# A change to a kernel

A Trainium2 kernel in Tile. Each change is traced through the code before it is run; then its result is given, and at the end why.

## The inputs

From the reference program:

~~~python
D_MODEL = 1024
BATCH = 1
SEQ = 256
DEPTH = 1
MEM_LEN = 256
DA_HEADS = 8
DA_DK = D_MODEL // (2 * DA_HEADS)
DA_DV = 2 * DA_DK
Q_BLOCK = 128
RET_HEADS = 4
RET_DV = D_MODEL // RET_HEADS
RET_DK = RET_DV // 2
RET_CHUNK = 128
MEM_HEADS = 4
MEM_DH = D_MODEL // MEM_HEADS
N_BRANCH = 3
BRANCH_W = D_MODEL
N_GROUPS = 4
EXPERTS_PER_GROUP = 4
N_EXPERTS = N_GROUPS * EXPERTS_PER_GROUP
EXPERT_TOPK = 2
D_FF_EXPERT = D_MODEL // 2
DEEPNORM_ALPHA = (2.0 * DEPTH) ** 0.25
DEEPNORM_BETA = (8.0 * DEPTH) ** -0.25
EPS = 1e-5
SPLIT_SIZES = (DA_HEADS * 2 * DA_DK, DA_HEADS * 2 * DA_DK, DA_HEADS * DA_DV,
               RET_HEADS * RET_DK, RET_HEADS * RET_DK, RET_HEADS * RET_DV, RET_HEADS * RET_DV,
               MEM_HEADS * MEM_DH, N_BRANCH * D_MODEL)
SPLIT_POINTS = tuple(int(v) for v in np.cumsum(SPLIT_SIZES)[:-1])
IN_WIDTH = int(sum(SPLIT_SIZES))
VALUE_SLOTS = (2, 5)
kernel_name = 'hybrid_diffattn_retention_memxattn_hmoe_deepnorm'
~~~

The reference program's inputs, by name, type and shape:

~~~text
x: float32 [1, 256, 1024]
mem: float32 [1, 256, 1024]
w_in: float32 [1, 1024, 10240]
b_gate: float32 [1, 3072]
w_mem_kv: float32 [1, 1024, 2048]
da_lambda: float32 [1, 4, 64]
da_norm_g: float32 [1, 128]
ret_gn_g: float32 [1, 1024]
ret_gn_b: float32 [1, 1024]
w_branch: float32 [1, 3, 1024, 1024]
w_o: float32 [1, 1024, 1024]
ln1_g: float32 [1, 1024]
ln1_b: float32 [1, 1024]
w_rg: float32 [1, 1024, 4]
b_rg: float32 [1, 4]
w_re: float32 [1, 1024, 16]
b_re: float32 [1, 16]
w1: float32 [1, 16, 1024, 512]
w3: float32 [1, 16, 1024, 512]
w2: float32 [1, 16, 512, 1024]
ln2_g: float32 [1, 1024]
ln2_b: float32 [1, 1024]
~~~

## The kernel

This version passes the check below. Parts that the changes do not touch are left out, as marked.

~~~python
import math
from contextlib import ExitStack
import concourse.bass as bass
import concourse.tile as tile
from concourse import mybir
from concourse._compat import with_exitstack
from concourse.masks import make_identity
F32 = mybir.dt.float32
F32R = mybir.dt.float32r
BF16 = mybir.dt.bfloat16
I32 = mybir.dt.int32
AF = mybir.ActivationFunctionType
OP = mybir.AluOpType
AX = mybir.AxisListType
PSUM = bass.MemoryType.PSUM
T, D = 256, 1024
KC = D // 128
NT = T // 128
ALPHA = 2.0 ** 0.25
EPS = 1e-5
LAM0 = 0.2
DA_H, RET_H, MEM_H = 8, 4, 4
NE = 16
FF = 512
SLOTS = 64
BIG = 1e30
RAW_BUFS = 16
HL_BUFS = 4
MEM_AT = (0, 1, 1, 2, 3, 5, 6, 7)
DA_AT = (0, 1, 2, 3, 5, 6, 7, 8, 10)
RET_AT = (0, 2, 4, 6)
DQ_AT = (0, 1)
DK_AT = (0, 2)
FINE = 7
ORDER = "uuxddudud"
ORDER_END = "uuxuuddxdd"
ORDER_LAST = "ddddx"
WARM = (5, 8, 19)
FALLBACK = True
def order(e):
    return ORDER if e + 2 < NE else ORDER_END if e + 1 < NE else ORDER_LAST
class Weights:
    def __init__(self, nc, pools, tiles, plain=(), fine=0):
        self.nc = nc
        self.raw_p, self.region = pools
# ... lines 46 to 53 left out
        self.done = 0
        self.lent = {}
    def load(self, where=None, parts=1, before=None):
# ... lines 57 to 61 left out
        if where is None:
            t = self.raw_p.tile([128, 2, 512], F32, name="raw")
# ... lines 64 to 67 left out
        rows, cols = src.shape[1:]
# ... lines 69 to 79 left out
    def lend(self, where, n=2):
        self.lent[where] = self.region(where, [128, 2 * n, 512], name="lraw")
        for h in range(n):
            self.load((where, h))
    def take_back(self, where):
        del self.lent[where]
    def free(self, j):
        del self.raw[j]
        self.load(self.where[j])
    def copy(self, limit):
        while self.copied < self.n and len(self.hl) < limit and self.copied in self.raw:
            j = self.copied
            self.copied += 1
            if j in self.plain:
                continue
            self.hl[j] = self.pair(j)
            self.nc.scalar.copy(self.hl[j][0], self.raw[j])
    def pair(self, j):
        return tuple(self.region(f"{n}{j % HL_BUFS}", [128, 2, 512], F32R, name=n) for n in ("hi", "lo"))
    def rest(self, count):
        while self.ready < self.copied and count > 0:
            j = self.ready
            self.ready += 1
            if j in self.plain:
                continue
            count -= 1
            hi, lo = self.hl[j]
            self.nc.vector.tensor_sub(lo, self.raw[j], hi)
            self.free(j)
    def split_row(self, kk, cols=512):
        j = self.copied
        if kk == 0:
            self.hl[j] = self.pair(j)
        hi, lo = self.hl[j]
        for c in range(0, 512, cols):
            cs = slice(c, c + cols)
            self.nc.scalar.copy(hi[:, kk, cs], self.raw[j][:, kk, cs])
            self.nc.vector.tensor_sub(lo[:, kk, cs], self.raw[j][:, kk, cs], hi[:, kk, cs])
        if kk == 1:
            self.copied = self.ready = j + 1
            self.free(j)
    def fill(self, limit):
        self.rest(self.n)
        while True:
            c = self.copied
            self.copy(min(limit, len(self.hl) + 1))
            self.rest(self.n)
            if self.copied == c:
                return
    def parts(self, j):
        return (self.raw[j],) if j in self.plain else self.hl[j]
    def used(self, j):
        self.done = j + 1
        if j in self.plain:
            self.free(j)
        else:
            del self.hl[j]
class Halves:
    def __init__(self, tiles):
        self.tiles = tiles
    def __getitem__(self, at):
        return self.tiles[at[1]][at[:1] + at[2:]]
def row_tiles(w):
    v = w.rearrange("(k p) n -> p k n", p=128)
    return [((lambda t: t), v[:, i:i + 2, :]) for i in range(0, v.shape[1], 2)]
def down_tiles(w2):
    v = w2.rearrange("(k p) n -> p k n", p=128)
    return [((lambda t: t.rearrange("p (k m) n -> p k (m n)", m=2)), v[:, i:i + 1, :]) for i in range(4)]
@with_exitstack
def tile_block(
    ctx: ExitStack,
    tc: tile.TileContext,
    xT: bass.AP,
    memT: bass.AP,
    x: bass.AP,
    w_in: bass.AP,
    w_mem_kv: bass.AP,
    cols: bass.AP,
    da_lambda: bass.AP,
    w_branch: bass.AP,
    w_o: bass.AP,
    ln: bass.AP,
    w_r: bass.AP,
    b_r: bass.AP,
    w1: bass.AP,
    w3: bass.AP,
    w2: bass.AP,
    out: bass.AP,
):
    nc = tc.nc
    ctx.enter_context(tc.manual_schedule())
    consts = ctx.enter_context(tc.tile_pool(name="consts", bufs=1))
    reg = ctx.enter_context(tc.tile_pool(name="reg", bufs=1))
    raw_p = ctx.enter_context(tc.tile_pool(name="rawp", bufs=RAW_BUFS))
    small = ctx.enter_context(tc.tile_pool(name="small", bufs=2))
    psum = ctx.enter_context(tc.tile_pool(name="psum", bufs=4, space=PSUM))
    def region(i, shape, dt=F32, name="r"):
        return reg.tile(shape, dt, name=f"{name}_{i}", tag=f"R{i}")
    def region5(shape, dt=F32, name="r"):
        return Halves([region(i, shape, dt, name) for i in ("5a", "5b")])
    scratch = reg.tile([128, 768], F32, name="scratch")
    pairs = region("A", [128, 2, 2, 256], name="pairs")
    wide = region("D", [128, 2, 384], name="wide")
    stage = ExitStack()
    banks = {"mm": psum, "sd": stage.enter_context(tc.tile_pool(name="psum_side", bufs=4, space=PSUM))}
    def bank(tag, shape, i=None):
        t = banks[tag].tile([128, 512], F32, name=tag, tag=tag if i is None else f"{tag}{i}")
        if shape is None:
            return t
        a, b = shape
        return t.rearrange("p (a b) -> p a b", a=a)
# ... lines 191 to 194 left out
    def block(w, c0):
        return row_tiles(w[:, c0:c0 + 512])
    def add(kind, g, src, c0):
        names.append((kind, g))
        tiles.extend(block(src, c0))
# ... lines 200 to 203 left out
    for i in range(2):
        add("dq", i, win, 512 * i)
        add("dk", i, win, 1024 + 512 * i)
        add("dv", i, win, 2048 + 512 * i)
    add("rq", 0, win, 3072)
    add("rk", 0, win, 3584)
    for i in range(2):
        add("rv", i, win, 4096 + 512 * i)
    for n in (2, 0, 1):
        if n == 1:
# ... lines 214 to 220 left out
    wo_r = block(w_o[0], 512)
    tiles += wo_l[:2] + wo_r[:2] + wo_l[2:] + wo_r[2:]
    ups = [[t for both in zip(block(w1[0, e], 0), block(w3[0, e], 0)) for t in both] for e in range(NE)]
    downs = [down_tiles(w2[0, e]) for e in range(NE)]
    nsplit = len(tiles)
    tiles += ups[0]
    for e in range(NE):
        todo = {"d": list(downs[e]), "u": list(ups[e + 1]) if e + 1 < NE else []}
        for c in order(e):
            for _ in range({"u": 2, "d": 1, "x": 0}[c]):
                tiles.append(todo[c].pop(0))
    W = Weights(nc, (raw_p, region), tiles, range(nsplit, len(tiles)), FINE)
    cols_t = consts.tile([128, 24 + 8 + 8 + 1 + 16], F32, name="cols_t")
    mraw = [raw_p.tile([128, KC // 2, T], F32, name="raw") for _ in range(2)]
    mv_ = memT.rearrange("(k p) t -> p k t", p=128)
    for i in range(2):
        W.load(parts=3 - i, before=lambda k: nc.sync.dma_start(mraw[0][:, 2 * i + k], mv_[:, 2 * i + k]))
    for k in range(0, 4, 2):
        nc.sync.dma_start(mraw[1][:, k:k + 2], mv_[:, 4 + k:6 + k])
    for _ in range(6):
        W.load()
    xraw = [raw_p.tile([128, KC // 2, T], F32, name="raw") for _ in range(2)]
    xv = xT.rearrange("(k p) t -> p k t", p=128)
    for i in range(2):
        nc.sync.dma_start(xraw[i], xv[:, 4 * i:4 * i + 4])
    nc.sync.dma_start(cols_t, cols)
    lam_t = scratch[:, 0:256].rearrange("p (a b) -> p a b", a=4)
    nc.sync.dma_start(lam_t, bass.AP(tensor=da_lambda.tensor, offset=da_lambda.offset, ap=[[0, 128], [1, 256]]))
    for _ in range(RAW_BUFS - 12):
        W.load()
    def split_to(hi, lo, src, step):
        n = src.shape[1]
        for k in range(0, n, step):
            nc.scalar.copy(hi[:, k:k + step], src[:, k:k + step])
            nc.vector.tensor_sub(lo[:, k:k + step], src[:, k:k + step], hi[:, k:k + step])
    junk = consts.tile([128, 128], F32, name="junk")
    nc.gpsimd.memset(junk, 1.0)
    nc.scalar.activation(junk[:, 0:1], junk[:, 0:1], AF.Exp)
    mh = region(2, [128, KC, T], F32R, "mh")
    ml = region(3, [128, KC, T], F32R, "ml")
    for k in range(4):
        split_to(mh[:, k:k + 1], ml[:, k:k + 1], mraw[0][:, k:k + 1], 1)
# ... lines 263 to 269 left out
    ident = consts.tile([128, 128], F32, name="ident")
    make_identity(nc, ident)
    dist = reg.tile([128, 384], F32, name="dist", tag="dist")
# ... lines 273 to 280 left out
    decay = reg.tile([128, RET_H, 256], F32, name="decay", tag="sel")
    for h in range(RET_H):
        nc.scalar.activation(decay[:, h, :], rel, AF.Exp, scale=math.log(1.0 - 2.0 ** (-5.0 - h)))
    before = consts.tile([128, 128], BF16, name="before")
# ... lines 285 to 287 left out
    ones = consts.tile([128, 128], BF16, name="ones")
    nc.gpsimd.memset(ones, 1.0)
    lower = consts.tile([128, 4, 4], F32, name="lower")
# ... lines 291 to 293 left out
    mhalf = consts.tile([128, 2], F32, name="mhalf")
    nc.gpsimd.memset(mhalf, -0.5)
    slot1 = consts.tile([128, SLOTS], F32, name="slot1")
    nc.gpsimd.iota(slot1, pattern=[[1, SLOTS]], base=1, channel_multiplier=0, allow_small_or_imprecise_dtypes=True)
    neglam = consts.tile([128, 1], F32, name="neglam")
    def late_inputs():
        for i in range(2):
            split_to(xh[:, 4 * i:4 * i + 4], xl[:, 4 * i:4 * i + 4], xraw[i], 2)
            W.load()
        lprod = scratch[:, 256:384].rearrange("p (a b) -> p a b", a=2)
        nc.vector.tensor_mul(lprod, lam_t[:, 0:4:2, :], lam_t[:, 1:4:2, :])
        lsum = small.tile([128, 2], F32, name="lsum", bufs=1)
        nc.vector.reduce_sum(lsum, lprod, axis=AX.X)
        lexp = small.tile([128, 2], F32, name="lexp", bufs=1)
        nc.scalar.activation(lexp, lsum, AF.Exp)
        nc.vector.tensor_sub(neglam, lexp[:, 1:2], lexp[:, 0:1])
        nc.vector.tensor_scalar(neglam, neglam, -LAM0, None, op0=OP.add)
    mm = {}
    def stationary(j, first, hi, lo, ah, al, k0):
        if first:
            mm[j // 4] = [bank("mm", (2, 256)) for _ in range(2)]
        for kk in range(2):
            k = k0 + kk
            for c in range(4):
                p = mm[j // 4][c // 2][:, c % 2, :]
                cs = slice(c * 128, c * 128 + 128)
                for i, (w, a) in enumerate(((hi, ah), (hi, al), (lo, ah))):
                    nc.tensor.matmul(p, w[:, kk, cs], a[:, k, :], start=(k == 0 and i == 0 and c % 2 == 0),
                                     stop=(k == KC - 1 and i == 2), skip_group_check=True)
    def moving(j, first, hi, lo, ah, al, k0):
        if first:
            mm[j // 4] = [bank("mm", None) for _ in range(2)]
        for kk in range(2):
            k = k0 + kk
            for t in range(NT):
                p = mm[j // 4][t]
                ts = slice(t * 128, t * 128 + 128)
                for i, (w, a) in enumerate(((hi, ah), (lo, ah), (hi, al))):
                    nc.tensor.matmul(p, a[:, k, ts], w[:, kk, :], start=(k == 0 and i == 0),
                                     stop=(k == KC - 1 and i == 2))
    R = {}
    for key, h, l in (("mk", 4, 9), ("mq", 6, 10)):
        R[key] = region(h, [128, KC, T], F32R, key), region(l, [128, KC, T], F32R, key + "l")
    R["mv"] = region5([128, D], F32R, "mv"), region(8, [128, NT, D], F32R, "mvl")
    def copy_out(dst, src, scale, eng):
        if eng == 0:
            nc.scalar.activation(dst, src, AF.Copy, scale=scale)
        elif scale == 1.0:
            nc.vector.tensor_copy(dst, src)
        else:
            nc.vector.tensor_scalar(dst, src, scale, None, op0=OP.mult)
    def evac_T(key, g, banks, scale):
        for i, p in enumerate(banks):
            c = 4 * g + 2 * i
            copy_out(R[key][:, c:c + 2, :], p, scale, i)
    def split_out(dst, k, cs, p, scale=1.0):
        hi, lo = (d[:, k, cs] for d in dst)
        nc.scalar.activation(hi, p, AF.Copy, scale=scale)
        if scale == 1.0:
            nc.vector.tensor_sub(lo, p, hi)
        else:
            nc.vector.scalar_tensor_tensor(lo, p, scale, hi, op0=OP.mult, op1=OP.subtract)
    halves = (slice(0, 64), slice(64, 128))
    def da_queries(q, hs, p):
        for c in range(2):
            a = halves[c]
            nc.scalar.activation(q[a, c, hs], p[a], AF.Copy, scale=64.0 ** -0.5)
        for c in range(2):
            a, b = halves[c], halves[1 - c]
            nc.vector.scalar_tensor_tensor(q[b, c, hs], p[a], 64.0 ** -0.5, q[a, c, hs], op0=OP.mult, op1=OP.subtract)
    def da_keys(k, hs, low, p):
        for c in range(2):
            a, b = halves[c], halves[1 - c]
            nc.scalar.copy(k[a, c, hs], p[a])
            nc.gpsimd.tensor_copy(k[b, c, hs], k[a, c, hs])
        for c in range(2):
            a = halves[c]
            nc.vector.tensor_sub(low[a], p[a], k[a, c, hs])
    def evac_rows(key, g, banks):
        for t, p in enumerate(banks):
            copy_out(R[key][:, t, 512 * g:512 * g + 512], p, 1.0, t)
    def evac(kind, g, banks):
        if kind in ("mk", "mq"):
# ... lines 377 to 379 left out
        elif kind in ("mv", "rv"):
# ... lines 381 to 384 left out
        elif kind == "rq":
            evac_T(kind, g, banks, 1.0)
        elif kind == "dq":
            R[kind, g] = region(2 + 2 * g, [128, 2, 4, T], F32R, "dq")
            for i, p in enumerate(banks):
                at(slot[kind, g] + 3 + DQ_AT[i], da_queries, R[kind, g], slice(2 * i, 2 * i + 2), p)
        elif kind == "dk":
            R[kind, g] = region5([128, 4, T], F32R, "dk") if g else region(3, [128, 2, 4, T], F32R, "dk")
            if g == 0:
                R["dkl"] = region(9, [128, DA_H, T], F32R, "dkl")
            for i, p in enumerate(banks):
                c = 4 * g + 2 * i
                at(slot[kind, g] + 3 + DK_AT[i], da_keys, R[kind, g], slice(2 * i, 2 * i + 2),
                   R["dkl"][:, c:c + 2, :], p)
        elif kind == "rk":
            evac_T(kind, g, banks, 128.0 ** -0.5)
        elif kind == "dv":
            if g == 0:
                R["dv"] = region(8, [128, NT, D], name="dv")
            evac_rows(kind, g, banks)
        elif kind == "rg":
            sg = region("B", [128, 2, 2, 256], name="sig")
            for i, p in enumerate(banks):
                c = 4 * g + 2 * i
                s = sg[:, i]
                nc.scalar.activation(s, p, AF.Sigmoid)
                nc.vector.tensor_mul(s, s, p)
                nc.vector.tensor_mul(R["yr"][:, c:c + 2, :], s, R["yr"][:, c:c + 2, :])
        elif kind[0] == "g":
            n = int(kind[1])
            if g == 0:
                R["gate"] = region(4, [128, KC, T], name="gate")
            for i in range(4):
                c = 4 * g + i
                nc.scalar.activation(R["gate"][:, c, :], banks[i // 2][:, i % 2, :], AF.Sigmoid,
                                     bias=cols_t[:, 8 * n + c:8 * n + c + 1])
        elif kind[0] == "b":
            n = int(kind[1])
            sg = None if n == 2 else region("B", [128, 2, 2, 256], name="sig")
            for i, p in enumerate(banks):
                c = slice(4 * g + 2 * i, 4 * g + 2 * i + 2)
                if n == 2:
                    nc.vector.tensor_mul(R["merged"][:, c, :], R["gate"][:, c, :], p)
                else:
                    s = sg[:, i]
                    nc.vector.tensor_mul(s, R["gate"][:, c, :], p)
                    nc.vector.tensor_add(R["merged"][:, c, :], R["merged"][:, c, :], s)
                if n == 1:
                    nc.scalar.copy(R["oh"][:, c, :], R["merged"][:, c, :])
                    nc.vector.tensor_sub(R["ol"][:, c, :], R["merged"][:, c, :], R["oh"][:, c, :])
    side = {}
    def at(slot, f, *a):
        side.setdefault(slot, []).append((f, a))
    def rsqrt_eps(dst, src, scale=1.0):
        nc.vector.tensor_scalar(dst, src, scale, EPS, op0=OP.mult, op1=OP.add)
        nc.gpsimd.tensor_tensor(dst, dst, mhalf[:, 0:dst.shape[1]], op=OP.pow)
    M = {}
    def products(p, pairs):
        n = len(pairs)
        for i, ((ah, al), (bh, bl)) in enumerate(pairs):
            nc.tensor.matmul(p, ah, bh, start=(i == 0), stop=False)
            nc.tensor.matmul(p, ah, bl, start=False, stop=False)
            nc.tensor.matmul(p, al, bh, start=False, stop=(i + 1 == n))
    def mem_scores(h, t):
        if t == 0:
            M[h, "s"] = bank("sd", (2, 256))
        products(M[h, "s"][:, t, :], [([q[:, 2 * h + i, t * 128:t * 128 + 128] for q in R["mq"]],
                                       [k[:, 2 * h + i, :] for k in R["mk"]]) for i in range(2)])
    def mem_max(h):
        s = M[h, "s"]
        st = M[h, "st"] = small.tile([128, 4, 2], F32, name="mst")
        nc.vector.reduce_max(st[:, 0, :], s, axis=AX.X)
        nc.vector.tensor_scalar(st[:, 1, :], st[:, 0, :], -1.0, None, op0=OP.mult)
    def mem_exp(h):
        s, st = M.pop((h, "s")), M[h, "st"]
        p = M[h, "p"] = pairs[:, h % 2]
        for t in range(NT):
            nc.scalar.activation(p[:, t, :], s[:, t, :], AF.Exp, bias=st[:, 1, t:t + 1], accum_out=st[:, 2, t:t + 1])
    def mem_norm(h):
        p, st = M[h, "p"], M.pop((h, "st"))
        nc.vector.reciprocal(st[:, 3, :], st[:, 2, :])
        for t in range(NT):
            nc.vector.tensor_scalar(p[:, t, :], p[:, t, :], st[:, 3, t:t + 1], None, op0=OP.mult)
    def mem_transpose(h):
        p = M.pop((h, "p"))
        b = bank("sd", (2, 256))
        for m in range(2):
            for t in range(NT):
                nc.tensor.transpose(b[:, m, t * 128:t * 128 + 128], p[:, t, m * 128:m * 128 + 128], ident)
        t = region("B", [128, 2, 2, 256], F32R, "mpT")
        pT = M[h, "pT"] = [t[:, i] for i in range(2)]
        nc.scalar.copy(pT[0], b)
        nc.vector.tensor_sub(pT[1], b, pT[0])
    def mem_av(h, e):
        if e == 0:
            M[h, "y"] = bank("sd", (2, 256))
        c = 256 * h + 128 * e
        products(M[h, "y"][:, e, :], [([v[:, m, c:c + 128] for v in R["mv"]], [p[:, m, :] for p in M[h, "pT"]])
                                      for m in range(2)])
        if e == 1:
            y = M.pop((h, "y"))
            if h == 0:
                R["ym"] = region(7, [128, KC, T], name="ym")
            nc.vector.tensor_copy(R["ym"][:, 2 * h:2 * h + 2, :], y)
    A = {}
# ... lines 490 to 509 left out
    def da_max(h):
        z = A[h, "z"]
        st = A[h, "st"] = small.tile([128, 4, 4], F32, name="dst")
        nc.vector.reduce_max(st[:, 0, 0:2], z[:, :, 0:256], axis=AX.X)
        nc.vector.reduce_max(st[:, 0, 2:4], z[:, :, 256:384], axis=AX.X)
        nc.vector.tensor_scalar(st[:, 1, :], st[:, 0, :], -1.0, None, op0=OP.mult)
    def da_exp(h):
        z, st = A[h, "z"], A[h, "st"]
        for i in range(4):
            ks = slice(0, 256) if i < 2 else slice(256, 384)
            nc.scalar.activation(z[:, i % 2, ks], z[:, i % 2, ks], AF.Exp, bias=st[:, 1, i:i + 1],
                                 accum_out=st[:, 2, i:i + 1])
    def da_combine(h):
        z, st = A.pop((h, "z")), A.pop((h, "st"))
        nc.vector.reciprocal(st[:, 3, :], st[:, 2, :])
        nc.vector.tensor_scalar(st[:, 0, 0:4:2], st[:, 3, 1:4:2], neglam, None, op0=OP.mult)
        a = wide[:, h % 2]
        for t, ks in ((0, slice(0, 256)), (1, slice(256, 384))):
            nc.vector.tensor_scalar(a[:, ks], z[:, 1, ks], st[:, 0, 2 * t:2 * t + 1], None, op0=OP.mult)
            nc.vector.scalar_tensor_tensor(a[:, ks], z[:, 0, ks], st[:, 3, 2 * t:2 * t + 1], a[:, ks],
                                           op0=OP.mult, op1=OP.add)
        A[h, "a"] = a
    def da_transpose(h):
        a = A.pop((h, "a"))
        b = bank("sd", None)
        for i in range(3):
            nc.tensor.transpose(b[:, i * 128:i * 128 + 128], a[:, i * 128:i * 128 + 128], ident)
        aT = scratch[:, 0:384]
        nc.scalar.copy(aT, b[:, 0:384])
        A[h, "aT"] = aT
    def da_av(h):
        aT = A.pop((h, "aT"))
        vs = slice(128 * h, 128 * h + 128)
        b = bank("sd", None)
        nc.tensor.matmul(b[:, 0:128], aT[:, 256:384], R["dv"][:, 0, vs], start=True, stop=True)
        for m in range(2):
            nc.tensor.matmul(b[:, 128:256], aT[:, 128 * m:128 * m + 128], R["dv"][:, m, vs], start=(m == 0),
                             stop=(m == 1))
        st = small.tile([128, 2], F32, name="dss")
        for t in range(NT):
            nc.scalar.activation(junk, b[:, 128 * t:128 * t + 128], AF.Square, accum_out=st[:, t:t + 1])
        A[h, "av"], A[h, "ss"] = b, st
    def da_rms(h):
        rs = A[h, "rs"] = small.tile([128, 2], F32, name="drs")
        rsqrt_eps(rs, A.pop((h, "ss")), 1.0 / 128)
    def da_scale(h):
        b, rs = A.pop((h, "av")), A.pop((h, "rs"))
        o = A[h, "o"] = scratch[:, 384:640].rearrange("p (t e) -> p t e", t=2)
        for t in range(NT):
            nc.vector.tensor_scalar(o[:, t, :], b[:, 128 * t:128 * t + 128], rs[:, t:t + 1], None, op0=OP.mult)
    def da_out(h):
        o = A.pop((h, "o"))
        b = bank("sd", None)
        for t in range(NT):
            nc.tensor.transpose(b[:, 128 * t:128 * t + 128], o[:, t, :], ident)
        if h == 0:
            R["yd"] = region(6, [128, KC, T], name="yd")
        nc.vector.tensor_scalar(R["yd"][:, h, :], b[:, 0:256], cols_t[:, 40:41], 1.0 - LAM0, op0=OP.mult, op1=OP.mult)
    G = {}
    def ret_scores(h):
        b = bank("sd", None)
        nc.tensor.matmul(b[:, 0:256], R["rk"][:, h, 0:128], R["rq"][:, h, :], start=True, stop=True)
        nc.tensor.matmul(b[:, 256:384], R["rk"][:, h, 128:256], R["rq"][:, h, 128:256], start=True, stop=True)
        s = wide[:, h % 2]
        nc.vector.tensor_mul(s[:, 0:256], b[:, 0:256], decay[:, h, :])
        nc.vector.tensor_mul(s[:, 256:384], b[:, 256:384], decay[:, h, 0:128])
        parts = region("B", [128, 2, 384], F32R, "rs")
        nc.scalar.copy(parts[:, 0], s)
        nc.vector.tensor_sub(parts[:, 1], s, parts[:, 0])
        G[h, "s"] = [parts[:, i] for i in range(2)]
    def ret_av(h):
        s = G.pop((h, "s"))
        vs = slice(256 * h, 256 * h + 256)
        b = bank("sd", (2, 256))
        for q, pairs_ in ((0, ((0, 0),)), (1, ((128, 0), (256, 1)))):
            products(b[:, q, :], [([p[:, c:c + 128] for p in s], [v[:, m, vs] for v in R["rv"]]) for c, m in pairs_])
        mv = G[h, "mv"] = small.tile([128, 2, 2], F32, name="bnm")
        rs = G[h, "rs"] = small.tile([128, 2], F32, name="bnr")
        for t in range(NT):
            bs = small.tile([128, 6], F32, name="bns")
            nc.vector.bn_stats(bs, b[:, t, :])
            nc.vector.bn_aggr(mv[:, t, :], bs)
        rsqrt_eps(rs, mv[:, :, 1])
        G[h, "av"] = b
    def ret_norm(h):
        b, mv, rs = G.pop((h, "av")), G.pop((h, "mv")), G.pop((h, "rs"))
        o = G[h, "o"] = pairs[:, h % 2]
        for t in range(NT):
            nc.vector.tensor_scalar(o[:, t, :], b[:, t, :], mv[:, t, 0:1], rs[:, t:t + 1], op0=OP.subtract,
                                    op1=OP.mult)
    def ret_out(h):
        o = G.pop((h, "o"))
        b = bank("sd", (2, 256))
        for e in range(2):
            for t in range(NT):
                nc.tensor.transpose(b[:, e, t * 128:t * 128 + 128], o[:, t, e * 128:e * 128 + 128], ident)
        if h == 0:
            R["yr"] = region(7, [128, KC, T], name="yr")
        for e in range(2):
            c = 2 * h + e
            nc.scalar.activation(R["yr"][:, c, :], b[:, e, :], AF.Identity, scale=cols_t[:, 24 + c:25 + c],
                                 bias=cols_t[:, 32 + c:33 + c])
    def late_loads():
        R["xt"] = region5([128, D], name="xt")
        for t in range(NT):
            nc.gpsimd.dma_start(R["xt"][:, t], x[0, 128 * t:128 * t + 128])
        R["ln1"] = region(2, [128, 2, D], name="ln1")
        nc.gpsimd.dma_start(R["ln1"], bass.AP(tensor=ln.tensor, offset=ln.offset, ap=[[0, 128], [1, 2 * D]]))
        R["wr"] = wide[:, 0, 0:160].rearrange("p (k n) -> p k n", k=KC)
        nc.gpsimd.dma_start(R["wr"], w_r.rearrange("(k p) n -> p k n", p=128))
        t = reg.tile([128, 384], F32, name="route", tag="dist")
        R["wrg"] = t[:, 0:320].rearrange("p (k a n) -> p k a n", k=KC, a=2)
        R["wsum"] = t[:, 320:360].rearrange("p (a n) -> p a n", a=2)
        R["br"] = t[:, 360:380]
        nc.gpsimd.dma_start(R["br"], bass.AP(tensor=b_r.tensor, offset=b_r.offset, ap=[[0, 128], [1, 20]]))
    def router_scale():
        wrg = R["wrg"]
        for n in range(2):
            c = 41 + 8 * n
            nc.vector.tensor_mul(wrg[:, :, n, :], R["wr"], cols_t[:, c:c + 8, None].to_broadcast([128, KC, 20]))
    def router_sums():
        b = bank("sd", None)
        nc.gpsimd.memset(junk, 1.0)
        for k in range(KC):
            nc.tensor.matmul(b[:, 0:40], junk, R["wrg"][:, k].rearrange("p a n -> p (a n)"), start=(k == 0),
                             stop=(k == KC - 1))
        wsum = R["wsum"]
        nc.vector.tensor_copy(wsum, b[:, 0:40].rearrange("p (a n) -> p a n", a=2))
        nc.vector.tensor_add(wsum[:, 1, :], wsum[:, 1, :], R["br"])
    slot = {}
    for gi, (kind, g) in enumerate(names):
        slot[kind, g] = 4 * gi
    def done(kind, g):
        return slot[kind, g] + 4
    for h in range(MEM_H):
        s = done("mq", 0) + 4 * h if h < 2 else done("mq", 1) + 3 * (h - 2)
        for d, f, *a in zip(MEM_AT, (mem_scores, mem_scores, mem_max, mem_exp, mem_norm, mem_transpose, mem_av, mem_av),
                            (0, 1, None, None, None, None, 0, 1)):
            at(s + d, f, h, *(x for x in a if x is not None))
    for h in range(DA_H):
        s = done("dv", 0) + 3 * h if h < 4 else done("dv", 1) + 3 * (h - 4)
        for d, f in zip(DA_AT, (da_scores, da_max, da_exp, da_combine, da_transpose, da_av, da_rms, da_scale, da_out)):
            at(s + d, f, h)
    for h in range(RET_H):
        s = done("rv", 1) + 2 + 3 * h
        for d, f in zip(RET_AT, (ret_scores, ret_av, ret_norm, ret_out)):
            at(s + d, f, h)
    at(slot["mv", 0] - 1, late_inputs)
    at(slot["b0", 0], late_loads)
    at(slot["g1", 0], router_scale)
    at(slot["g1", 0] + 2, router_sums)
    def split_y(key, k):
        if k == 0:
            R["fh"] = region(8, [128, KC, T], F32R, name="fh")
            R["fl"] = region(9, [128, KC, T], F32R, name="fl")
        src = R[key]
        nc.scalar.copy(R["fh"][:, k:k + 2, :], src[:, k:k + 2, :])
        nc.vector.tensor_sub(R["fl"][:, k:k + 2, :], src[:, k:k + 2, :], R["fh"][:, k:k + 2, :])
    for key, b in (("ym", "b2"), ("yd", "b0"), ("yr", "b1")):
        for i in range(4):
            at(slot[b, 0] - 7 + i, split_y, key, 2 * i)
    at(done("rv", 1) + 17, W.lend, 3)
    at(done("rv", 1) + 17, W.lend, "A", 1)
    at(slot["b0", 0] - 3, W.lend, 6)
    at(slot["b1", 0] - 3, W.lend, 7)
    def start_group(kind, g):
        if g:
            return
        if kind == "rq":
            t = region(2, [128, KC, T], name="rqk")
            R["rq"], R["rk"] = t[:, 0:4, :], t[:, 4:8, :]
        elif kind == "b2":
            R["merged"] = region(10, [128, KC, T], name="merged")
        elif kind == "b1":
            R["oh"] = region(0, [128, KC, T], F32R, "oh")
            R["ol"] = region(1, [128, KC, T], F32R, "ol")
    nproj = 4 * len(names)
    for j in range(nproj):
        kind, g = names[j // 4]
        first = j % 4 == 0
        if first:
            start_group(kind, g)
        hi, lo = W.parts(j)
        if kind[0] == "m" and kind != "mq":
            ah, al = mh, ml
        elif kind[0] == "b":
            ah, al = R["fh"], R["fl"]
        else:
            ah, al = xh, xl
        f = moving if kind in ("mv", "dv", "rv") else stationary
        f(j, first, hi, lo, ah, al, 2 * (j % 4))
        W.used(j)
        if j % 4 == 3:
            evac(kind, g, mm.pop(j // 4))
        W.fill(HL_BUFS)
        for fn, a in side.pop(j, []):
            fn(*a)
    assert not side
    xt, ln1, wrg, wsum = R["xt"], R["ln1"], R["wrg"], R["wsum"]
    z = [[bank("mm", None) for _ in range(2)] for _ in range(NT)]
    x1 = xt
    x1h = region(8, [128, NT, D], F32R, "x1h")
    x1l = region(9, [128, NT, D], F32R, "x1l")
    preT = region(4, [128, KC, T], name="preT")
    L = small.tile([128, NT, 20], F32, name="L", bufs=1)
    def wo_mm(i, t):
        hi, lo = W.parts(nproj + i)
        hf = (i // 2) % 2
        for kk in range(2):
            k = 4 * (i // 4) + 2 * (i % 2) + kk
            ts = slice(t * 128, t * 128 + 128)
            for n, (w, a) in enumerate(((hi, R["oh"]), (lo, R["oh"]), (hi, R["ol"]))):
                nc.tensor.matmul(z[t][hf], a[:, k, ts], w[:, kk, :], start=(k == 0 and n == 0),
                                 stop=(k == KC - 1 and n == 2))
    class Stats:
        def __init__(self):
            self.st = small.tile([128, 2, 6], F32, name="lnst")
            self.mv = small.tile([128, 2], F32, name="lnmv")
            self.rs = small.tile([128, 1], F32, name="lnrs")
        def half(self, h, src):
            nc.vector.bn_stats(self.st[:, h, :], src)
        def finish(self):
            nc.vector.bn_aggr(self.mv, self.st)
            rsqrt_eps(self.rs, self.mv[:, 1:2])
        def shift(self):
            d = small.tile([128, 1], F32, name="shift")
            nc.vector.scalar_tensor_tensor(d, self.mv[:, 0:1], -1.0, self.rs, op0=OP.mult, op1=OP.mult)
            return d
    def halves_of(a):
        return [a[:, 0:512], a[:, 512:1024]]
    def ln1_half(s, t, h):
        v = xt[:, t, 512 * h:512 * h + 512]
        nc.vector.scalar_tensor_tensor(v, v, ALPHA, z[t][h], op0=OP.mult, op1=OP.add)
        s.half(h, v)
    lb = [None, None]
    def pre_T(t, h):
        b = bank("sd", (4, 128))
        for i in range(4):
            k = 4 * h + i
            nc.tensor.transpose(b[:, i, :], xt[:, t, k * 128:k * 128 + 128], ident)
        nc.scalar.copy(preT[:, 4 * h:4 * h + 4, t * 128:t * 128 + 128], b)
    def raw_logits(t, h):
        if h == 0:
            lb[t] = bank("sd", None)
        for k in range(4 * h, 4 * h + 4):
            nc.tensor.matmul(lb[t][:, 0:20], preT[:, k, t * 128:t * 128 + 128], wrg[:, k, 0, :], start=(k == 0),
                             stop=(k == KC - 1))
    def logits(t, s):
        nrs = small.tile([128, 1], F32, name="nrs")
        nc.vector.tensor_scalar(nrs, s.rs, -1.0, None, op0=OP.mult)
        q = small.tile([128, 20], F32, name="lq")
        nc.vector.scalar_tensor_tensor(q, wsum[:, 0, :], s.mv[:, 0:1], lb[t][:, 0:20], op0=OP.mult, op1=OP.subtract)
        nc.vector.scalar_tensor_tensor(L[:, t, :], q, nrs, wsum[:, 1, :], op0=OP.mult, op1=OP.add)
    def warm(n):
        wp = bank("sd", None)
        for i in range(n):
            nc.tensor.matmul(wp[:, 0:128], ones, ones, start=True, stop=True)
    nc.scalar.activation(junk[:, 0:1], cols_t[:, 0:1], AF.Exp)
    nc.vector.tensor_scalar(junk, ident, ALPHA, None, op0=OP.mult)
    for i in range(4):
        for t in range(NT):
            wo_mm(i, t)
        W.used(nproj + i)
        W.fill(HL_BUFS)
    W.lend(10)
    W.lend("B", 1)
    for i in range(4, 8):
        wo_mm(i, 0)
    g1, b1 = halves_of(ln1[:, 0]), halves_of(ln1[:, 1])
    s0, s1 = Stats(), Stats()
    for h in range(2):
        ln1_half(s0, 0, h)
    s0.finish()
    d0, d1 = halves_of(x1[:, 0]), halves_of(x1[:, 1])
    def x1_dve(d, s, h, stage):
        if stage == 0:
            nc.vector.scalar_tensor_tensor(d[h], d[h], s.mv[:, 0:1], g1[h], op0=OP.subtract, op1=OP.mult)
        else:
            nc.vector.scalar_tensor_tensor(d[h], d[h], s.rs, b1[h], op0=OP.mult, op1=OP.add)
    def x1_pool(d, s, h, shift):
        nc.scalar.activation(d[h], d[h], AF.Identity, scale=s.rs, bias=shift)
        nc.gpsimd.tensor_mul(d[h], d[h], g1[h])
        nc.gpsimd.tensor_add(d[h], d[h], b1[h])
    def x1_hi(t, h):
        hs = slice(512 * h, 512 * h + 512)
        nc.scalar.copy(x1h[:, t, hs], x1[:, t, hs])
    def x1_lo(t, h, eng):
        hs = slice(512 * h, 512 * h + 512)
        eng.tensor_sub(x1l[:, t, hs], x1[:, t, hs], x1h[:, t, hs])
    def wo_last(i):
        wo_mm(i, 1)
        W.used(nproj + i)
        for n in ("hi", "lo"):
            W.lend(f"{n}{i % HL_BUFS}", 1)
    acc = [None, None]
    def acc_init(t):
        acc[t] = [bank("mm", None) for _ in range(2)]
        for h in range(2):
            nc.tensor.matmul(acc[t][h], junk, x1[:, t, 512 * h:512 * h + 512], start=True, stop=True)
# ... lines 809 to 843 left out
    def st_tile(shape, name, dt=F32):
        return small.tile(shape, dt, name=name, bufs=1)
# ... lines 846 to 870 left out
    place = consts.tile([128, NT, NE], F32, name="place")
    nc.vector.scalar_tensor_tensor(place, pb[:, 0:32].rearrange("p (t e) -> p t e", t=NT), 1.0, Af, op0=OP.add,
                                   op1=OP.mult)
    counts = consts.tile([128, NE + 1], I32, name="counts")
    cnt_f = st_tile([128, NE + 1], "cnt_f")
    nc.vector.tensor_copy(cnt_f[:, 0:NE], pb[:, 32:48])
    Q = {}
    def weights_1():
# ... lines 879 to 886 left out
        of = Q["o"] = o.rearrange("p n t g e -> p n t (g e)")
        gex = Q["gex"] = st_tile([128, NT, 4], "gex")
        nc.vector.tensor_sub(gex, L[:, :, 0:4], gmax[:, :, None].to_broadcast([128, NT, 4]))
        nc.scalar.activation(gex, gex, AF.Exp)
        ev = Q["ev"] = scratch[:, 704:768].rearrange("p (n t e) -> p n t e", n=2, t=NT)
        for n in range(2):
            nc.vector.tensor_mul(ev[:, n], of[:, n], L[:, :, 4:20])
        top = st_tile([128, 2, NT], "top")
        nc.vector.reduce_sum(top, ev, axis=AX.X)
        e2 = Q["e2"] = st_tile([128, NT], "e2")
        nc.vector.tensor_sub(e2, top[:, 1], top[:, 0])
        nc.scalar.activation(e2, e2, AF.Exp)
    def weights_2():
        nc.vector.reduce_max(cnt_f[:, NE:], cnt_f[:, 0:NE], axis=AX.X)
        gsum = st_tile([128, NT], "gsum")
        nc.vector.reduce_sum(gsum, Q["gex"], axis=AX.X)
        nc.vector.tensor_copy(counts, cnt_f)
        den = st_tile([128, NT], "den")
        nc.vector.scalar_tensor_tensor(den, Q["e2"], 1.0, gsum, op0=OP.add, op1=OP.mult)
        cc = Q["cc"] = st_tile([128, 2, NT], "cc")
        nc.vector.reciprocal(cc[:, 0], den)
        nc.vector.tensor_mul(cc[:, 1], cc[:, 0], Q["e2"])
    def weights_3():
        nc.scalar.activation(st_tile([128, 1], "pre"), cols_t[:, 0:1], AF.Silu)
        of, ev, cc = Q["o"], Q["ev"], Q["cc"]
        for n in range(2):
            nc.vector.tensor_mul(ev[:, n], of[:, n], cc[:, n, :, None].to_broadcast([128, NT, 16]))
        nc.vector.tensor_add(ev[:, 0], ev[:, 0], ev[:, 1])
        Cw = Q["Cw"] = late_t[:, 128:192].rearrange("p (t e n) -> p t e n", t=NT, e=NE)
        nc.vector.tensor_copy(Cw[:, :, :, 0], ev[:, 0])
        nc.vector.tensor_sub(Cw[:, :, :, 1], ev[:, 0], Cw[:, :, :, 0])
    B = {}
    E = {"sel": reg.tile([128, 1024], F32R, name="sel", tag="sel")}
    def batch_select(key, entries):
        s = E["sel"][:, 0:512].rearrange("p (t i s) -> p t i s", t=NT, i=4)
        if entries[0][0] != entries[1][0]:
            e0 = entries[0][0]
            for t in range(NT):
                nc.vector.tensor_tensor(s[:, t], slot1[:, None, :].to_broadcast([128, 4, SLOTS]),
                                        place[:, t, e0:e0 + 4, None].to_broadcast([128, 4, SLOTS]), op=OP.is_equal)
        else:
            for i, (e, base) in enumerate(entries):
                q = small.tile([128, NT], F32, name="plc")
                nc.vector.tensor_scalar(q, place[:, :, e], -float(base), None, op0=OP.add)
                nc.vector.tensor_tensor(s[:, :, i], slot1[:, None, :].to_broadcast([128, NT, SLOTS]),
                                        q[:, :, None].to_broadcast([128, NT, SLOTS]), op=OP.is_equal)
        B[key, "S"] = s
    def batch_gather(key, i):
        if i == 0:
            B[key, "xg"] = region((4, 2)[key % 2], [128, KC, 4 * SLOTS], name="xg")
        s = B[key, "S"]
        b = bank("sd", (2, 256), 2 + i % 2)
        for kk in range(2):
            k = 2 * i + kk
            for n, (src, t) in enumerate((src, t) for src in (x1h, x1l) for t in range(NT)):
                nc.tensor.matmul(b[:, kk, :], src[:, t, k * 128:k * 128 + 128], s[:, t], start=(n == 0), stop=(n == 3))
        eng = nc.vector.tensor_copy if key == 0 and i % 2 else nc.scalar.copy
        eng(B[key, "xg"][:, 2 * i:2 * i + 2, :], b)
# ... lines 945 to 964 left out
        def step(j, q):
            for kk in range(2):
                x = B[key, "xg"][:, 2 * q + kk, SLOTS * i:SLOTS * i + SLOTS]
                for m in range(2):
                    w, = wq.parts(j + m)
                    nc.tensor.matmul(p[64 * m:64 * m + 64, :], x, w[:, kk, :], start=(q == 0 and kk == 0),
                                     stop=(q == 3 and kk == 1), skip_group_check=True)
            for m in range(2):
                wq.used(j + m)
            if q == 3:
                nc.scalar.copy(r, p)
            return 2
        return step
    def hidden(r, last=False):
        hm = (r[:, 0:256] if last else scratch[:, 512:768]).rearrange("p (f s) -> p f s", f=4)
        h = {}
        def turn():
            p = h["p"] = bank("sd", (4, 128), 3)
            for f in range(4):
                nc.tensor.transpose(p[:, f, :], r[:, f * 128:f * 128 + 128], ident)
        def gate():
            nc.scalar.activation(hm, h["p"][:, :, 0:SLOTS], AF.Silu)
        def product():
            nc.vector.tensor_mul(hm, hm, h["p"][:, :, SLOTS:128])
        return hm, turn, gate, product
# ... lines 990 to 1008 left out
    def y_tile(where):
        return region(where, [128, 2, 512], F32R, "y")
    def scatter(y, st):
        for t in range(NT):
            for m in range(2):
                nc.tensor.matmul(acc[t][m], st[:, t * 128:t * 128 + 128], y[:, m, :], start=False, stop=True,
                                 skip_group_check=True)
    def scatter_last(y, st):
        for n in range(2):
            for t in range(NT):
                for m in range(2):
                    rs = slice(64 * m, 64 * m + 64)
                    nc.tensor.matmul(acc[t][m], st[rs, t * 128:t * 128 + 128], y[rs, n, :], start=False, stop=True,
                                     skip_group_check=True)
    batch_select(0, [(i, 0) for i in range(4)])
    stage.close()
    banks["sd"] = ctx.enter_context(tc.tile_pool(name="psum_experts", bufs=1, space=PSUM))
# ... lines 1026 to 1031 left out
    late_t = reg.tile([128, 192], F32R, name="late", tag="dist")
# ... lines 1033 to 1046 left out
    y = y_tile("5b")
    def shape(e):
        for f in h[e][1:]:
            f()
    def add(e):
        scatter(y, B[e // 4, "ST", e % 4])
# ... lines 1053 to 1122 left out
    sm = small.tile([128, 2], F32, name="dss")
    sq = small.tile([128, 2], F32, name="drs")
    nm = small.tile([128, 1], F32, name="shift")
    rs1 = small.tile([128, 1], F32, name="nrs")
# ... lines 1127 to 1131 left out
    def part(t, h):
        return f[:, t, 512 * h:512 * h + 512]
    def centre(t, h):
        m, op = (s0.mv[:, 0:1], OP.subtract) if t == 0 else (nm, OP.add)
        nc.vector.scalar_tensor_tensor(part(t, h), acc[t][h], m, ln2[:, 0, 512 * h:512 * h + 512], op0=op, op1=OP.mult)
    def scale(t, h, eng):
        v, rs, b = part(t, h), (s0.rs, rs1)[t], ln2[:, 1, 512 * h:512 * h + 512]
        if eng is nc.vector:
            eng.scalar_tensor_tensor(v, v, rs, b, op0=OP.mult, op1=OP.add)
        else:
            nc.scalar.activation(v, v, AF.Copy, scale=rs)
            eng.tensor_add(v, v, b)
        nc.sync.dma_start(out[0, 128 * t:128 * t + 128, 512 * h:512 * h + 512], v)
    nc.vector.tensor_scalar(nm, sm[:, 0:1], sm[:, 1:2], -1.0 / D, op0=OP.add, op1=OP.mult)
    centre(0, 0)
    nc.scalar.activation(scr, acc[1][0], AF.Square, bias=nm, accum_out=sq[:, 0:1])
    scale(0, 0, nc.gpsimd)
    nc.scalar.activation(scr, acc[1][1], AF.Square, bias=nm, accum_out=sq[:, 1:2])
    centre(0, 1)
    scale(0, 1, nc.vector)
    nc.vector.tensor_scalar(rs1, sq[:, 0:1], sq[:, 1:2], None, op0=OP.add)
    rsqrt_eps(rs1, rs1, 1.0 / D)
    centre(1, 0)
    centre(1, 1)
    scale(1, 0, nc.vector)
    scale(1, 1, nc.vector)
def kernel(**inputs):
    import numpy as np
    import concourse.bacc as bacc
    from concourse.bass_utils import run_bass_kernel_spmd
    v = {k: np.asarray(a) for k, a in inputs.items()}
    x, mem = v["x"][0], v["mem"][0]
    cols = np.concatenate([v["b_gate"][0].reshape(24, 128), v["ret_gn_g"][0].reshape(8, 128),
                           v["ret_gn_b"][0].reshape(8, 128), v["da_norm_g"][0].reshape(1, 128),
                           v["ln1_g"][0].reshape(8, 128), v["ln1_b"][0].reshape(8, 128)], axis=0).T
    ln = np.concatenate([v["ln1_g"], v["ln1_b"], v["ln2_g"], v["ln2_b"]], axis=0)
    w_r = np.concatenate([v["w_rg"][0], v["w_re"][0]], axis=1)
    b_r = np.concatenate([v["b_rg"], v["b_re"]], axis=1)
    feeds = dict(xT=x.T, memT=mem.T, x=v["x"], w_in=v["w_in"], w_mem_kv=v["w_mem_kv"], cols=cols,
                 da_lambda=v["da_lambda"], w_branch=v["w_branch"], w_o=v["w_o"], ln=ln, w_r=w_r, b_r=b_r,
                 w1=v["w1"], w3=v["w3"], w2=v["w2"])
    nc = bacc.Bacc("TRN2", target_bir_lowering=False, num_devices=1)
    arrays, args = {}, []
    for name, a in feeds.items():
        a = np.ascontiguousarray(a)
        arrays[f"in_{name}_dram"] = a
        args.append(nc.dram_tensor(f"in_{name}_dram", a.shape, mybir.dt.from_np(a.dtype), kind="ExternalInput").ap())
    args.append(nc.dram_tensor("out_0_dram", (1, T, D), F32, kind="ExternalOutput").ap())
    with tile.TileContext(nc) as tc:
        tile_block(tc, *args)
    r = run_bass_kernel_spmd(nc, [arrays], core_ids=[0])
    return r.results[0]["out_0_dram"]
~~~

## The check

Each version is built for the chip and then run in the instruction-level simulator with its race detector on. The run must end, and the outputs must be finite and agree with the reference within bounds. A version can fail by a data race, a semaphore race, a deadlock, NaN or inf, wrong values, a read of memory that it has not written, or a refusal by the build. The simulator fills memory that was never written with NaN and refuses most reads of bytes that still belong to an earlier tile. Tile gives a tile its slot at its first write; tiles of one tag take their slots in the order in which the code first writes them, while other ready work may be reordered; a deadlock over slots is found when the kernel is built.

## Change 1, to the kernel above

~~~diff
--- before.py
+++ after.py
@@ -155,6 +155,7 @@
     w_in: bass.AP,
     w_mem_kv: bass.AP,
     cols: bass.AP,
+    b_gate: bass.AP,
     da_lambda: bass.AP,
     w_branch: bass.AP,
     w_o: bass.AP,
@@ -230,7 +231,7 @@
             for _ in range({"u": 2, "d": 1, "x": 0}[c]):
                 tiles.append(todo[c].pop(0))
     W = Weights(nc, (raw_p, region), tiles, range(nsplit, len(tiles)), FINE)
-    cols_t = consts.tile([128, 24 + 8 + 8 + 1 + 16], F32, name="cols_t")
+    cols_t = consts.tile([128, 8 + 8 + 1 + 16], F32, name="cols_t")
     mraw = [raw_p.tile([128, KC // 2, T], F32, name="raw") for _ in range(2)]
     mv_ = memT.rearrange("(k p) t -> p k t", p=128)
     for i in range(2):
@@ -411,27 +412,25 @@
                 nc.vector.tensor_mul(s, s, p)
                 nc.vector.tensor_mul(R["yr"][:, c:c + 2, :], s, R["yr"][:, c:c + 2, :])
         elif kind[0] == "g":
-            n = int(kind[1])
+            cs = slice(512 * g, 512 * g + 512)
             if g == 0:
-                R["gate"] = region(4, [128, KC, T], name="gate")
-            for i in range(4):
-                c = 4 * g + i
-                nc.scalar.activation(R["gate"][:, c, :], banks[i // 2][:, i % 2, :], AF.Sigmoid,
-                                     bias=cols_t[:, 8 * n + c:8 * n + c + 1])
+                R["gate"] = region(4, [128, NT, D], name="gate")
+            for t, p in enumerate(banks):
+                o = R["gate"][:, t, cs]
+                for c, n, bias in R.pop(("bias", g)) if t else R["bias", g]:
+                    nc.vector.tensor_add(o[:, c:c + n], p[:, c:c + n], bias)
+                nc.scalar.activation(o, o, AF.Sigmoid)
         elif kind[0] == "b":
             n = int(kind[1])
-            sg = None if n == 2 else region("B", [128, 2, 2, 256], name="sig")
-            for i, p in enumerate(banks):
-                c = slice(4 * g + 2 * i, 4 * g + 2 * i + 2)
+            cs = slice(512 * g, 512 * g + 512)
+            sg = None if n == 2 else region("B", [128, 2, 512], name="sig")
+            for t, p in enumerate(banks):
+                m = R["merged"][:, t, cs]
                 if n == 2:
-                    nc.vector.tensor_mul(R["merged"][:, c, :], R["gate"][:, c, :], p)
+                    nc.vector.tensor_mul(m, R["gate"][:, t, cs], p)
                 else:
-                    s = sg[:, i]
-                    nc.vector.tensor_mul(s, R["gate"][:, c, :], p)
-                    nc.vector.tensor_add(R["merged"][:, c, :], R["merged"][:, c, :], s)
-                if n == 1:
-                    nc.scalar.copy(R["oh"][:, c, :], R["merged"][:, c, :])
-                    nc.vector.tensor_sub(R["ol"][:, c, :], R["merged"][:, c, :], R["oh"][:, c, :])
+                    nc.vector.tensor_mul(sg[:, t], R["gate"][:, t, cs], p)
+                    nc.vector.tensor_add(m, m, sg[:, t])
     side = {}
     def at(slot, f, *a):
         side.setdefault(slot, []).append((f, a))
@@ -564,7 +563,7 @@
             nc.tensor.transpose(b[:, 128 * t:128 * t + 128], o[:, t, :], ident)
         if h == 0:
             R["yd"] = region(6, [128, KC, T], name="yd")
-        nc.vector.tensor_scalar(R["yd"][:, h, :], b[:, 0:256], cols_t[:, 40:41], 1.0 - LAM0, op0=OP.mult, op1=OP.mult)
+        nc.vector.tensor_scalar(R["yd"][:, h, :], b[:, 0:256], cols_t[:, 16:17], 1.0 - LAM0, op0=OP.mult, op1=OP.mult)
     G = {}
     def ret_scores(h):
         b = bank("sd", None)
@@ -607,8 +606,8 @@
             R["yr"] = region(7, [128, KC, T], name="yr")
         for e in range(2):
             c = 2 * h + e
-            nc.scalar.activation(R["yr"][:, c, :], b[:, e, :], AF.Identity, scale=cols_t[:, 24 + c:25 + c],
-                                 bias=cols_t[:, 32 + c:33 + c])
+            nc.scalar.activation(R["yr"][:, c, :], b[:, e, :], AF.Identity, scale=cols_t[:, c:c + 1],
+                                 bias=cols_t[:, 8 + c:9 + c])
     def late_loads():
         R["xt"] = region5([128, D], name="xt")
         for t in range(NT):
@@ -625,7 +624,7 @@
     def router_scale():
         wrg = R["wrg"]
         for n in range(2):
-            c = 41 + 8 * n
+            c = 17 + 8 * n
             nc.vector.tensor_mul(wrg[:, :, n, :], R["wr"], cols_t[:, c:c + 8, None].to_broadcast([128, KC, 20]))
     def router_sums():
         b = bank("sd", None)
@@ -672,6 +671,30 @@
     at(done("rv", 1) + 17, W.lend, "A", 1)
     at(slot["b0", 0] - 3, W.lend, 6)
     at(slot["b1", 0] - 3, W.lend, 7)
+    def merged_T(k):
+        b = bank("sd", (2, 256))
+        for i in range(2):
+            for t in range(NT):
+                ks = slice(128 * (k + i), 128 * (k + i) + 128)
+                nc.tensor.transpose(b[:, i, 128 * t:128 * t + 128], R["merged"][:, t, ks], ident)
+        nc.scalar.copy(R["oh"][:, k:k + 2, :], b)
+        nc.vector.tensor_sub(R["ol"][:, k:k + 2, :], b, R["oh"][:, k:k + 2, :])
+    def bias_rows(n, g, places):
+        R["bias", g], c = [], 0
+        for place in places():
+            m = place.shape[1]
+            o = b_gate.offset + 1024 * n + 512 * g + c
+            nc.gpsimd.dma_start(place, bass.AP(tensor=b_gate.tensor, offset=o, ap=[[0, 128], [1, m]]))
+            R["bias", g].append((c, m, place))
+            c += m
+    def split_row():
+        return [reg.tile([128, 384], F32, name="brow", tag="dist"), scratch[:, 640:768]]
+    flat = wide.rearrange("p a b -> p (a b)")
+    for n, after in ((2, done("dv", 1) + 9), (0, done("g2", 1)), (1, done("g0", 1))):
+        at(after, bias_rows, n, 0, split_row if n != 1 else (lambda: [flat[:, 256:768]]))
+        at(max(after, done("dv", 1) + 19) + 1, bias_rows, n, 1, lambda: [scratch[:, 0:512]])
+    at(slot["b1", 1] + 1, merged_T, 0)
+    at(slot["b1", 1] + 2, merged_T, 2)
     def start_group(kind, g):
         if g:
             return
@@ -679,7 +702,7 @@
             t = region(2, [128, KC, T], name="rqk")
             R["rq"], R["rk"] = t[:, 0:4, :], t[:, 4:8, :]
         elif kind == "b2":
-            R["merged"] = region(10, [128, KC, T], name="merged")
+            R["merged"] = region(10, [128, NT, D], name="merged")
         elif kind == "b1":
             R["oh"] = region(0, [128, KC, T], F32R, "oh")
             R["ol"] = region(1, [128, KC, T], F32R, "ol")
@@ -696,7 +719,7 @@
             ah, al = R["fh"], R["fl"]
         else:
             ah, al = xh, xl
-        f = moving if kind in ("mv", "dv", "rv") else stationary
+        f = moving if kind in ("mv", "dv", "rv") or kind[0] in "gb" else stationary
         f(j, first, hi, lo, ah, al, 2 * (j % 4))
         W.used(j)
         if j % 4 == 3:
@@ -764,13 +787,16 @@
         wp = bank("sd", None)
         for i in range(n):
             nc.tensor.matmul(wp[:, 0:128], ones, ones, start=True, stop=True)
-    nc.scalar.activation(junk[:, 0:1], cols_t[:, 0:1], AF.Exp)
+    nc.scalar.activation(junk[:, 0:1], mhalf[:, 0:1], AF.Exp)
     nc.vector.tensor_scalar(junk, ident, ALPHA, None, op0=OP.mult)
     for i in range(4):
         for t in range(NT):
             wo_mm(i, t)
         W.used(nproj + i)
         W.fill(HL_BUFS)
+        if i == 1:
+            merged_T(4)
+            merged_T(6)
     W.lend(10)
     W.lend("B", 1)
     for i in range(4, 8):
@@ -907,7 +933,7 @@
         nc.vector.reciprocal(cc[:, 0], den)
         nc.vector.tensor_mul(cc[:, 1], cc[:, 0], Q["e2"])
     def weights_3():
-        nc.scalar.activation(st_tile([128, 1], "pre"), cols_t[:, 0:1], AF.Silu)
+        nc.scalar.activation(st_tile([128, 1], "pre"), mhalf[:, 0:1], AF.Silu)
         of, ev, cc = Q["o"], Q["ev"], Q["cc"]
         for n in range(2):
             nc.vector.tensor_mul(ev[:, n], of[:, n], cc[:, n, :, None].to_broadcast([128, NT, 16]))
@@ -1161,13 +1187,12 @@
     from concourse.bass_utils import run_bass_kernel_spmd
     v = {k: np.asarray(a) for k, a in inputs.items()}
     x, mem = v["x"][0], v["mem"][0]
-    cols = np.concatenate([v["b_gate"][0].reshape(24, 128), v["ret_gn_g"][0].reshape(8, 128),
-                           v["ret_gn_b"][0].reshape(8, 128), v["da_norm_g"][0].reshape(1, 128),
+    cols = np.concatenate([v["ret_gn_g"][0].reshape(8, 128), v["ret_gn_b"][0].reshape(8, 128), v["da_norm_g"][0].reshape(1, 128),
                            v["ln1_g"][0].reshape(8, 128), v["ln1_b"][0].reshape(8, 128)], axis=0).T
     ln = np.concatenate([v["ln1_g"], v["ln1_b"], v["ln2_g"], v["ln2_b"]], axis=0)
     w_r = np.concatenate([v["w_rg"][0], v["w_re"][0]], axis=1)
     b_r = np.concatenate([v["b_rg"], v["b_re"]], axis=1)
-    feeds = dict(xT=x.T, memT=mem.T, x=v["x"], w_in=v["w_in"], w_mem_kv=v["w_mem_kv"], cols=cols,
+    feeds = dict(xT=x.T, memT=mem.T, x=v["x"], w_in=v["w_in"], w_mem_kv=v["w_mem_kv"], cols=cols, b_gate=v["b_gate"],
                  da_lambda=v["da_lambda"], w_branch=v["w_branch"], w_o=v["w_o"], ln=ln, w_r=w_r, b_r=b_r,
                  w1=v["w1"], w3=v["w3"], w2=v["w2"])
     nc = bacc.Bacc("TRN2", target_bir_lowering=False, num_devices=1)
~~~

### Trace

1. Hunks in order.
 - Signature: `b_gate` is inserted after `cols`.
 - `cols_t` shrinks from 57 to 33 columns.
 - `evac`, "g": gate becomes `[128, NT, D]` in R4, with bias rows added by VectorE, then an in-place sigmoid. "b": `merged` is token-major, `sg` is `[128, 2, 512]` in RB, and the `oh`/`ol` writes go.
 - `da_out`, `ret_out` and `router_scale` get new column numbers.
 - New `merged_T` (PSUM tag `sd`), `bias_rows` (gpsimd DMA into tag `dist`, `scratch`, `wide`) and their slots.
 - `merged` shape in R10; "g" and "b" kinds use `moving`.
 - Two table-warming activations read `mhalf`; two `merged_T` calls join the output loop.
 - Host: `cols` loses `b_gate`, `feeds` gains it.

2. Do arguments and columns still line up? `feeds` runs `w_mem_kv, cols, b_gate, da_lambda`, and the signature has the same order. `cols` is now gn_g 0-7, gn_b 8-15, da_norm 16, ln1_g 17-24, ln1_b 25-32. The reads are `cols_t[:, c:c + 1]`, `8 + c`, `16:17`, and `17 + 8 * n` for eight columns, ending at 33. All match. `mhalf` is memset at setup, so both warming reads find written bytes; their results feed nothing (`junk` is rewritten next).

3. Does `moving` give the orientation that evac expects? It writes `p` of `[128, 512]`, one bank per t, with `a[:, k, ts]` stationary and `w[:, kk, :]` moving. Result: tokens on partitions, features 512g to 512g+511 on the free axis. Each bank has one group, started at `k == 0 and i == 0`. That is one whole 2 KiB bank, two per group as in `stationary`. "rg" begins with r, stays stationary, and its evac still expects `(2, 256)`. `kind[0] in "gb"` catches g0-g2 and b0-b2 only. Consistent.

4. Slots. Let S be `slot["dv", 1]`. The printed adds give rq S+4, rk S+8, rv S+12 and S+16. The body of the n loop is left out in lines 214 to 220; its names suggest g then b for n=2, 0, with rg before g1. On that reading: g2 S+20/24, b2 S+28/32, g0 S+36/40, b0 S+44/48, rg S+52/56, g1 S+60/64, b1 S+68/72, end S+76. Evac of a group happens at its slot +3, before that j's side work.

5. Bias row, n=2, g=0: side slot S+4+9 = S+13. It takes `tag="dist"` and `scratch[:, 640:768]`. Who still needs `dist`? `da_scores` is left out and may read it; head 7 starts at S+4+9 = S+13. Its `at` is registered earlier in the code, so it runs before `bias_rows` in that list. The other DA and RET functions printed do not name `dist`; RET reads `decay`, a separate tile. So the old tile's last accessor precedes the new first write, and the slot wait points backward only. `scratch` 640:768 is outside `aT` (0:384) and `o` (384:640). `da_scores` being unseen, its own scratch use, if any, cannot be stated. The read is at evac S+23. Closed as far as printed lines go.

6. Bias row, n=2, g=1: `max(S+13, S+23)+1` = S+24, into `scratch[:, 0:512]`. Does head 7 of DA still use it? Its start is S+13: transpose S+18, av S+19, scale S+21, `da_out` S+23. All precede S+24. Read at evac S+27. Closed by `DA_AT` ending in 10.

7. n=0: g=0 at S+28, a second `brow`; the first was read at S+23 and nothing else holds it. Read at S+39. g=1 at S+29 into scratch 0:512, read S+43. `late_loads` takes tag `dist` for `route` at S+44, after S+39. n=1: g=0 at S+44 in `flat[:, 256:768]`; `R["wr"]` is `wide[:, 0, 0:160]`, flat 0 to 159, disjoint. The last `ret_scores` on `wide` is S+4+16+2+9 = S+31, finished with `s` there. Read S+63. g=1 at S+45, read S+67. The dict keys: `R.pop(("bias", g)) if t` removes each entry on t=1, before the next write of that key.

8. Widths: 384 + 128 = 512, `c` advancing 0, 384. Source offset `1024 * n + 512 * g + c` with step 0 over 128 partitions; a DMA source may repeat, as the Trainium skill says of DMA access patterns, and the destination names each byte once. Previously column `8 * n + c` held the same 128 values. `tensor_add` takes one PSUM input and one SBUF input, both from partition 0; the skill's PSUM page allows VectorE one PSUM tensor input. GpSimd here only issues the DMA to SBUF.

9. Could the DMAs block the gpsimd queue for ever? Each waits for earlier readers of its bytes, and those readers depend on instructions earlier in the code. No edge runs forward.

10. Are gate and merged sized and live properly? `NT * D` = 2048 = `KC * T`. Gate is re-tiled at g==0 for g2, g0, g1; the previous gate's last read is b2 or b0 evac, earlier. `sg` holds 1024 elements as before. RB's last RET user is `ret_av` at S+33, before b0's evac S+47.

11. `merged_T(0)` at S+73, `merged_T(2)` at S+74: they read features 0-511, complete at evac S+71. `oh`, `ol` are tiled in `start_group` at S+68, and their old contents (xh/xl presumably) were last used at S+67. Transpose of `merged[:, t, 128(k+i)...]` puts that feature chunk on partitions at tokens 128t: `oh[:, k:k+2, :]` gets the wanted layout. Four fp32 transposes fill one bank and none accumulates into another, which the PSUM page calls fine. `ol` takes the bank minus `oh`, one PSUM input.

12. Does `wo_mm` read `oh` chunks before they exist? `k = 4 * (i // 4) + 2 * (i % 2) + kk`: i=0 reads 0,1; i=1 reads 2,3; i=2 reads 0,1; i=3 reads 2,3; i=4 first reads 4,5. `merged_T(4)` and `(6)` come after i==1, with b1 g=1 evacuated at S+75. So chunks 4-7 are written in time. `W.lend(10)` comes after the loop, hence after merged's last read; `W.lend("B", 1)` follows the last `sg` use.

13. PSUM pools: `merged_T` uses `sd`, four rotating banks, still open until `stage.close()`. Its readers are issued directly after the transposes, so each bank is released. `z` keeps its `mm` order. `assert not side` holds: the latest new slot is S+74, below S+76.

14. Weighing. No printed line yields a fault. The riskiest access is the early reuse of tag `dist` at S+13, closed by head 7's `at` being registered before `bias_rows` in the same slot; next is `oh` 4-7, closed by `if i == 1` ahead of i=4. Residual doubt lies in `da_scores` and the left-out names. The forecast is a pass.

Verdict before the run: it passes the check (chance of passing: 88 in 100).

### Result

The version passed the check. It also gave the right result on a Trainium2 chip.

## Why change 1 passed

A near version produced NaN or inf:

~~~text
NonfiniteError: dt.float32@cols_t_78_set:[[33, 128], [1, 1]]_acted has 126 nonfinite elements, 98.4375%
~~~

From that version to this one:

~~~diff
--- before.py
+++ after.py
@@ -788,5 +788,5 @@
         for i in range(n):
             nc.tensor.matmul(wp[:, 0:128], ones, ones, start=True, stop=True)
-    nc.scalar.activation(junk[:, 0:1], cols_t[:, 0:1], AF.Exp)
+    nc.scalar.activation(junk[:, 0:1], mhalf[:, 0:1], AF.Exp)
     nc.vector.tensor_scalar(junk, ident, ALPHA, None, op0=OP.mult)
     for i in range(4):
@@ -934,5 +934,5 @@
         nc.vector.tensor_mul(cc[:, 1], cc[:, 0], Q["e2"])
     def weights_3():
-        nc.scalar.activation(st_tile([128, 1], "pre"), cols_t[:, 0:1], AF.Silu)
+        nc.scalar.activation(st_tile([128, 1], "pre"), mhalf[:, 0:1], AF.Silu)
         of, ev, cc = Q["o"], Q["ev"], Q["cc"]
         for n in range(2):
~~~

The easiest place to break is a dead value. `cols_t` now starts with `ret_gn_g` instead of `b_gate`, so an untouched `cols_t[:, 0:1]` in the two table-warming activations would silently get new input.

The near version kept that operand and failed on `cols_t_78_set:[[33, 128], [1, 1]]_acted`. Step 33 is the new width, and the shape is one column over 128 partitions. 126 of 128 results were nonfinite (98.4375%). The two finite ones make unwritten memory unlikely. Overflow of `AF.Exp` on large `ret_gn_g` values is likely, and Exp comes before Silu. The message names neither the function nor the values, and the inputs are not printed.

This version reads `mhalf[:, 0:1]`, filled by `nc.gpsimd.memset(mhalf, -0.5)`, so Exp and Silu stay finite whatever the parameters hold. In the earlier kernel, column 0 of `cols_t` held the first 128 values of `b_gate`, and the same lines passed the check with them.

The rule is the check's as observed in the message: a nonfinite activation result stops the run even if nothing uses it. By the code, `tensor_scalar(junk, ident, ALPHA, ...)` overwrites the Exp result. Harm on a chip from the near version: not run.

The other moves hold by slot order: `merged_T(4)` and `merged_T(6)` run at `i == 1`, before `wo_mm` at i=4 reads chunk 4.

The trace in hindsight. The pass was reached without its main reason: step 2 closed the warming reads with "their results feed nothing", which is true of their use but misses that an unused nonfinite activation result still fails the check, so moving the Exp read off column 0 of `cols_t` was necessary. Step 14 then ranked `dist` reuse as riskiest; the near run shows the column-0 operand was. Recounted and right: the 33 columns, head 7 at S+13 to S+23, bias reads at S+23, S+27, S+39, S+43, S+63, S+67, and chunk 4 first read at i=4. Step 4's slots, step 5's `da_scores` and step 11's "xh/xl presumably" rested on left-out lines. The pass shows no fault there on this run, without proving those details.

To carry over. When a packed constant tensor is reordered, check every remaining reader of its old columns, including dummy table-warming activations, since this check rejects nonfinite activation results even when they are unused.
